# A change to a kernel

A Trainium2 kernel in Tile for eight cores. Each change is traced through the code before it is run; then its result is given, and at the end why.

## The inputs

From the reference program:

~~~python
D_MODEL = 1024
BATCH = 1
SEQ = 256
DEPTH = 1
CHUNK = 64
SB_BLOCK = 128
SB_HEADS = 8
SB_HEAD_DIM = 64
SB_WIDTH = SB_HEADS * SB_HEAD_DIM
RET_HEADS = 8
RET_QK_DIM = 64
RET_V_DIM = 128
RET_QK_WIDTH = RET_HEADS * RET_QK_DIM
RET_V_WIDTH = RET_HEADS * RET_V_DIM
IN_COLS = 3 * SB_WIDTH + 2 * RET_QK_WIDTH + 2 * RET_V_WIDTH
N_BRANCHES = 2
ROPE_BASE = 10000.0
N_GROUPS = 4
EXPERTS_PER_GROUP = 4
N_EXPERTS = N_GROUPS * EXPERTS_PER_GROUP
TOP_K_IN_GROUP = 2
D_FF_EXPERT = 512
EPS = 1e-6
kernel_name = "hybrid_stickbreak_retention_hmoe"
_drawn_inputs = setup_float32
def setup_float32(seed: int = 0) -> dict:
    key = jax.random.key(0)
    ks = jax.random.split(key, 20)
    f32 = jnp.float32
    def w(k, shape, fan_in):
        return jax.random.normal(k, shape, f32) * (fan_in ** -0.5)
    def gain(k, shape):
        return 1.0 + 0.02 * jax.random.normal(k, shape, f32)
    L = DEPTH
    return {
        "x": jax.random.normal(ks[0], (BATCH, SEQ, D_MODEL), f32),
        "norm_mix_g": gain(ks[1], (L, D_MODEL)),
        "w_in": w(ks[2], (L, D_MODEL, IN_COLS), D_MODEL),
        "w_gate": w(ks[3], (L, D_MODEL, N_BRANCHES * D_MODEL), D_MODEL),
        "b_gate": 0.02 * jax.random.normal(ks[4], (L, N_BRANCHES * D_MODEL), f32),
        "w_sb_out": w(ks[5], (L, SB_WIDTH, D_MODEL), SB_WIDTH),
        "w_ret_out": w(ks[6], (L, RET_V_WIDTH, D_MODEL), RET_V_WIDTH),
        "ret_norm_g": gain(ks[7], (L, RET_V_WIDTH)),
        "w_out": w(ks[8], (L, D_MODEL, D_MODEL), D_MODEL),
        "norm_ffn_g": gain(ks[9], (L, D_MODEL)),
        "w_group_router": w(ks[10], (L, D_MODEL, N_GROUPS), D_MODEL),
        "b_group_router": 0.01 * jax.random.normal(ks[11], (L, N_GROUPS), f32),
        "w_expert_router": w(ks[12], (L, D_MODEL, N_EXPERTS), D_MODEL),
        "b_expert_router": 0.01 * jax.random.normal(ks[13], (L, N_EXPERTS), f32),
        "w_exp_gate": w(ks[14], (L, N_EXPERTS, D_MODEL, D_FF_EXPERT), D_MODEL),
        "w_exp_up": w(ks[15], (L, N_EXPERTS, D_MODEL, D_FF_EXPERT), D_MODEL),
        "w_exp_down": w(ks[16], (L, N_EXPERTS, D_FF_EXPERT, D_MODEL), D_FF_EXPERT),
        "norm_final_g": gain(ks[17], (D_MODEL,)),
    }
def setup_float32(seed=0):
    import zlib
    import numpy as np
    out = dict(_drawn_inputs(seed))
    spreads = {}
    factors = {'b_gate': 4.699,
     'ret_norm_g': 22.508,
     'b_group_router': 32.787,
     'b_expert_router': 28.134,
     'norm_final_g': 8.255,
     'norm_ffn_g': 7.38}
    for name, (base, spread) in spreads.items():
        noise = np.random.default_rng([zlib.crc32(name.encode()), seed]).standard_normal(out[name].shape)
        drawn = base * np.exp(spread * noise) if base else spread * noise
        out[name] = __import__('jax').numpy.asarray(drawn.astype(out[name].dtype))
    for name, factor in factors.items():
        out[name] = (out[name] * factor).astype(out[name].dtype)
    return out
def setup_inputs():
    return {k: jnp.asarray(v).astype(jnp.bfloat16) for k, v in setup_float32(0).items()}
~~~

## The kernel

This version passes the check below. Parts that the changes do not touch are left out, as marked.

~~~python
import ml_dtypes
import numpy as np
import concourse.bass as bass
from concourse import mybir
F32 = mybir.dt.float32
F32R = mybir.dt.float32r
BF16 = mybir.dt.bfloat16
ALU = mybir.AluOpType
ACTF = mybir.ActivationFunctionType
AX = mybir.AxisListType
GROUPS = [list(range(8))]
EPS = 1e-6
# ... lines 13 to 29 left out
def _tables():
# ... lines 31 to 38 left out
    s = np.arange(256)[:, None]
    t = np.arange(256)[None, :]
    dist = np.where(s // 64 <= t // 64, np.abs(t - s), 1e9)
    swap = np.zeros((128, 128))
    for d in range(128):
        swap[d, (d + 64) % 128] = 1.0
    i = np.arange(128)
    b = {
        "nmask": np.where(i[:, None] < i[None, :], 0.0, -1e30),
        "ntri": np.where(i[:, None] >= i[None, :], -1.0, 0.0),
        "swap": swap,
        "dist": np.concatenate([dist[:128, :], dist[128:, 128:]], 1),
    }
    btab, bo = _pack(b, ml_dtypes.bfloat16)
    ident = np.ascontiguousarray(np.eye(128).astype(ml_dtypes.bfloat16))
    lg = np.log(1.0 - 2.0 ** (-5.0 - np.arange(8, dtype=np.float64))).astype(np.float32)
    lgt = np.ascontiguousarray(np.repeat(lg[:, None], 128, 1))
    i = np.arange(128)
    m = {
# ... lines 58 to 63 stand in the diff
    for c in range(8):
        hb[c, :, c % 2] = 1.0
    return ftab, fo, btab, bo, ident, lgt, mtab, mo, np.ascontiguousarray(hb)
def kernel(tc, ins, outs):
    nc = tc.nc
    PSUM = bass.MemoryType.PSUM
    ftab, fo, btab, bo, idt, lgt, mtab, mo, hbt = _tables()
    fdram = nc.inline_tensor(ftab, "ftab")
    bdram = nc.inline_tensor(btab, "btab")
    idram = nc.inline_tensor(idt, "idt")
# ... lines 74 to 93 stand in the diff
        def ld(dst, n, src, off):
            nc.sync.dma_start(w[:, :, dst:dst + n], src[:, :, bass.ds(spid * n + off, n)])
        ld(0, 64, win, 1536)
        ld(64, 64, win, 2048)
        ft = sb.tile([128, ftab.shape[1]], F32, name="ft")
        ld(128, 64, win, 0)
        ld(192, 64, win, 512)
# ... lines 101 to 109 stand in the diff
        nc.sync.dma_start(wrt[:], ins["w_ret_out"][0].rearrange("(h d) c -> d h c", d=128))
        wsb = sb.tile([128, 8, 128], BF16, name="wsb")
        for q in range(2):
            nc.sync.dma_start(wsb[q * 64:q * 64 + 64], ins["w_sb_out"][0].rearrange("(h d) c -> d h c", d=64))
        wof = sb.tile([128, 8, 1024], BF16, name="wof")
        wosrc = ins["w_out"][0].rearrange("(r p) c -> p r c", p=128)
# ... lines 116 to 118 left out
        def ld_out(q):
            nc.sync.dma_start(wof[:, 2 * q:2 * q + 2], wosrc[:, 2 * q:2 * q + 2])
        def ld_exp(u):
            q, k = divmod(u, 3)
            es = slice(q * 2, q * 2 + 2)
            if k == 0:
                nc.sync.dma_start(wg[:, es], ins["w_exp_gate"][0, es].rearrange("e (p j) f -> p e j f", j=8))
            elif k == 1:
                nc.sync.dma_start(wu[:, es], ins["w_exp_up"][0, es].rearrange("e (p j) f -> p e j f", j=8))
# ... lines 128 to 159 stand in the diff
        nc.vector.tensor_copy(gmixf[:], gmix[:])
        xT = sb.tile([128, 8, 256], F32R, name="xT")
        xv = x[:].rearrange("p t (k j) -> p t j k", j=8)
        xp = [bank(q, [128, 2, 256], BF16, name=f"xp{q}") for q in range(4)]
# ... lines 164 to 175 stand in the diff
        wsrc = w[:, :, 0:128].rearrange("p j (s h d) -> p j s h d", s=2, h=2)
# ... lines 177 to 195 stand in the diff
        qkp = bank(4, [128, 256], name="qkp")
        qrp = bank(6, [128, 256], name="qrp")
        feat(qkp[:], 0, 128)
        feat(qrp[:], 832, 128)
        rbp = bank(5, [128, 256], name="rbp")
        nc.tensor.matmul(rbp[:], onesr[:], diag[:].rearrange("p t n -> p (t n)"), start=True, stop=True)
        rb = sb.tile([128, 256], F32, name="rb")
        nc.scalar.copy(rb[:], rbp[:])
        dec = sb.tile([128, 384], F32, name="dec")
        nc.scalar.activation(dec[:], br("dist"), ACTF.Exp, scale=lg[:])
        t1 = sb.tile([128, 256], F32, name="t1")
        nc.vector.tensor_tensor(out=t1[:], in0=qkp[:], in1=fr("cos"), op=ALU.mult)
        t2 = sb.tile([128, 256], F32, name="t2")
        nc.vector.tensor_tensor(out=t2[:], in0=qrp[:], in1=fr("sin"), op=ALU.mult)
# ... lines 210 to 244 stand in the diff
        nc.scalar.activation(za[:], zp[:], ACTF.Abs)
        nc.scalar.activation(za[:], za[:], ACTF.Exp, scale=-1.0)
        nc.scalar.activation(za[:], za[:], ACTF.Ln, bias=1.0)
        tkp = bank(7, [128, 2, 256], name="tkp")
# ... lines 249 to 293 stand in the diff
        yrall = sb.tile([128, 8, 256], F32R, name="yrall", tag="yrhs")
        ld_out(0)
        with tc.collective(replica_groups=GROUPS, shared_outs=[ysall[:], yrall[:]], sems=2) as cc:
            r1, r2 = cc.sems
            i1 = cc.remote_dma_broadcast_einops(ysall[:], yssend[:], remote_sem=r1, repeat="R p f -> S p R f")
            i2 = cc.remote_dma_broadcast_einops(yrall[:], yrsend[:], remote_sem=r2, repeat="R p f -> S p R f")
            gate(wof[0:1, 2, 0:2])
            cc.wait_inc(r1, i1, acquire=[ysall[:]])
            cc.wait_inc(r2, i2, acquire=[yrall[:]])
# ... lines 303 to 305 left out
        nc.vector.tensor_copy(wr[:, :, 576:704], w[:, :, 576:704])
        nc.scalar.copy(wr[:, :, 704:832], w[:, :, 704:832])
        gp = bank(3, [128, 2, 256], name="gp")
        for s in range(2):
            feat(gp[:, s, :], 576 + s * 128, 128)
        gt = sb.tile([128, 2, 256], F32, name="gt", tag="sqgt")
# ... lines 312 to 355 stand in the diff
                nc.tensor.matmul(sbp[q][:], wsb[q * 64:q * 64 + 64, r, :], ysall[q * 64:q * 64 + 64, r, :], start=r == 0, stop=r == 7)
        rtp = bank(6, [128, 256], name="rtp")
# ... lines 358 to 362 left out
        for q in range(2):
            qs = slice(q * 128, q * 128 + 128)
            nc.vector.tensor_tensor(out=m1[:, qs], in0=sbp[q][:], in1=gt[:, 0, qs], op=ALU.mult)
        nc.vector.tensor_tensor(out=m2[:], in0=rtp[:], in1=gt[:, 1, :], op=ALU.mult)
        nc.vector.tensor_tensor(out=mix[:], in0=m1[:], in1=m2[:], op=ALU.add)
# ... lines 368 to 371 left out
        mall = sb.tile([128, 8, 64], BF16, name="mall")
        with tc.collective(replica_groups=GROUPS, shared_outs=[mall[:]], shared_ins=[msend[:]], sems=1) as cc:
            (recv,) = cc.sems
# ... lines 375 to 418 stand in the diff
        goff = sb.tile([32, 4], F32, name="goff")
        nc.vector.tensor_scalar(out=goff[:], in0=lo[:, 0:4], scalar1=gm[:], scalar2=-1e30, op0=ALU.is_lt, op1=ALU.mult)
        msk = sb.tile([32, 4, 4], F32, name="msk")
        nc.vector.tensor_tensor(out=msk[:], in0=lo[:, 4:20].rearrange("p (g e) -> p g e", g=4), in1=goff[:].unsqueeze(2).to_broadcast([32, 4, 4]), op=ALU.add)
# ... lines 423 to 426 left out
        nc.vector.tensor_scalar(out=nv1[:], in0=top[:, 0:1], scalar1=-1.0, scalar2=None, op0=ALU.mult)
        ee = sb.tile([32, 16], F32, name="ee")
        nc.scalar.activation(ee[:], mskf, ACTF.Exp, bias=nv1[:])
        cmb = sb.tile([32, 16], F32, name="cmb")
        s2 = sb.tile([32, 1], F32, name="s2")
        nc.vector.scalar_tensor_tensor(out=cmb[:], in0=mskf, scalar=top[:, 1:2], in1=ee[:], op0=ALU.is_ge, op1=ALU.mult, accum_out=s2[:])
# ... lines 433 to 453 stand in the diff
        nc.vector.scalar_tensor_tensor(out=own[:], in0=ctok[:, :, 8:16], scalar=hb[:, 1:2], in1=owt[:], op0=ALU.mult, op1=ALU.add)
        gmx = sb.tile([128, 2, 2], F32, name="gmx")
        nc.vector.tensor_reduce(out=gmx[:], in_=own[:].rearrange("p i (g e) -> p i g e", g=2), axis=AX.X, op=ALU.max)
        ind = sb.tile([128, 2, 2], BF16, name="ind")
# ... lines 458 to 465 stand in the diff
        nc.tensor.matmul(cump[:, 4:6], onesb[:], ind[:, 0, :], start=False, stop=False, skip_group_check=True)
        nc.tensor.matmul(cump[:, 4:6], onesb[:], ind[:, 1, :], start=False, stop=True, skip_group_check=True)
        slot = sb.tile([128, 2, 2], F32, name="slot")
        nc.vector.tensor_tensor(out=slot[:].rearrange("p i g -> p (i g)"), in0=cump[:, 0:4], in1=nind[:].rearrange("p i g -> p (i g)"), op=ALU.add)
# ... lines 470 to 476 stand in the diff
                for g in range(2):
                    nc.vector.tensor_scalar(out=P[:, i, g, :], in0=mr(it), scalar1=slot[:, i, g:g + 1], scalar2=None, op0=ALU.is_equal)
            hs = sb.tile([128, 8, 2, 128], BF16, name="hs", tag="yrhs")
            for b in range(4):
                gp_ = bank(b, [128, 2, 256], name="gp_")
                for k in range(2):
                    c = 2 * b + k
                    for i in range(2):
                        nc.tensor.matmul(gp_[:, k, :], htok[:, i, c * 128:c * 128 + 128], P[:, i, :, :].rearrange("p g n -> p (g n)"), start=i == 0, stop=i == 1)
                dst = hs[:, 2 * b:2 * b + 2].rearrange("p c g n -> p c (g n)")
                if b % 2:
                    nc.scalar.copy(dst, gp_[:])
# ... lines 489 to 495 stand in the diff
                        e = 4 * b + k
                        nc.tensor.matmul(cbp[:, k, :], own[:, i, e:e + 1].to_broadcast([128, 128]), P[:, i, b, :], start=i == 0, stop=i == 1)
                nc.scalar.copy(cb[:, 4 * b:4 * b + 4, :], cbp[:])
            ysb = sb.tile([128, 2, 1024], BF16, name="ysb", tag="wys")
            PT = sb.tile([128, 2, 256], BF16, name="PT")
            hid = [None] * 8
            yT = {}
            yg = {}
            def down(e):
                g = e // 4
                if e % 4 == 0:
                    yg[g] = [bank(2 * g + h_, [128, 512], name=f"yg{g}{h_}") for h_ in range(2)]
                for h_ in range(2):
                    nc.tensor.matmul(yg[g][h_][:], hid[e][:], wd[:, e, h_ * 512:h_ * 512 + 512], start=e % 4 == 0, stop=e % 4 == 3)
                if e % 4 == 3:
# ... lines 511 to 522 stand in the diff
                    gu = bank(4 + e % 2, [128, 2, 128], name="gu")
                    for u, wt_ in enumerate((wg, wu)):
                        for c in range(8):
                            nc.tensor.matmul(gu[:, u, :], wt_[:, e, c, :], hs[:, c, g, :], start=c == 0, stop=c == 7)
                    sl = sb.tile([128, 128], F32, name="sl", tag="sl", bufs=2)
                    nc.scalar.activation(sl[:], gu[:, 0, :], ACTF.Silu)
                    pu = sb.tile([128, 128], F32, name="pu", tag="pu", bufs=2)
# ... lines 530 to 535 stand in the diff
                        for i in range(2):
                            nc.tensor.transpose(ptp[:, g, i, :], P[:, i, g, :], identb)
                    nc.vector.tensor_copy(PT[:].rearrange("p g (i t) -> p g i t", i=2), ptp[:])
                if e > 0:
                    down(e - 1)
# ... lines 541 to 591 stand in the diff
~~~

## The check

Each version is built for the chip and then run in the instruction-level simulator with its race detector on. The run must end, and the outputs must be finite and agree with the reference within bounds. A version can fail by a data race, a semaphore race, a deadlock, NaN or inf, wrong values, a read of memory that it has not written, or a refusal by the build. The simulator fills memory that was never written with NaN and refuses most reads of bytes that still belong to an earlier tile. Tile gives a tile its slot at its first write; tiles of one tag take their slots in the order in which the code first writes them, while other ready work may be reordered; a deadlock over slots is found when the kernel is built.

## Change 1, to the kernel above

~~~diff
--- before.py
+++ after.py
@@ -58,6 +58,7 @@
         "tri": np.where(i[:, None] < i[None, :], 1.0, 0.0),
         "iota0": np.repeat(i[None, :], 128, 0),
         "iota1": np.repeat(i[None, :] + 128, 128, 0),
+        "bsum": np.where((i[:, None] % 16 == i[None, :] % 16) & (i[:, None] // 64 == i[None, :] // 64), 1.0, 0.0),
     }
     mtab, mo = _pack(m, ml_dtypes.bfloat16)
     hb = np.zeros((8, 128, 2), np.float32)
@@ -74,20 +75,20 @@
     mdram = nc.inline_tensor(mtab, "mtab")
     hdram = nc.inline_tensor(hbt, "hbt")
     ldram = nc.inline_tensor(lgt, "lgt")
-    ACT, DVE, PE, SP = (mybir.EngineType.Activation, mybir.EngineType.DVE, mybir.EngineType.PE, mybir.EngineType.SP)
-    with tc.tile_pool(name="sb", bufs=1) as sb, tc.tile_pool(name="ps", bufs=1, space=PSUM) as ps, tc.manual_schedule(engines={ACT, DVE, PE, SP}):
+    ACT, DVE, PE, SP, POOL = (mybir.EngineType.Activation, mybir.EngineType.DVE, mybir.EngineType.PE, mybir.EngineType.SP, mybir.EngineType.Pool)
+    with tc.tile_pool(name="sb", bufs=1) as sb, tc.tile_pool(name="ps", bufs=1, space=PSUM) as ps, tc.manual_schedule(engines={ACT, DVE, PE, SP, POOL}):
         def bank(i, shape, dt=F32, name=None):
             return ps.tile(shape, dt, tag=f"b{i}", name=name)
+        spid = nc.sync.partition_id()
         x = sb.tile([128, 2, 1024], BF16, name="x", tag="xh")
-        nc.sync.dma_start(x[:, 0, :], ins["x"][0, 0:128, :])
         identt = sb.tile([128, 128], BF16, name="identt")
+        nc.scalar.dma_start(x[:, 0, :], ins["x"][0, 0:128, :])
         nc.scalar.dma_start(identt[:], idram[:, :])
-        nc.sync.dma_start(x[:, 1, :], ins["x"][0, 128:256, :])
+        nc.scalar.dma_start(x[:, 1, :], ins["x"][0, 128:256, :])
         identb = identt[:]
         nc.scalar.preload_act_table_set(LNEXP)
         gmix = sb.tile([128, 8], BF16, name="gmix")
-        nc.scalar.dma_start(gmix[:], ins["norm_mix_g"][0].rearrange("(p j) -> p j", j=8))
-        spid = nc.sync.partition_id()
+        nc.gpsimd.dma_start(gmix[:], ins["norm_mix_g"][0].rearrange("(p j) -> p j", j=8))
         w = sb.tile([128, 8, 832], BF16, name="w", tag="wys")
         win = ins["w_in"][0].rearrange("(p j) c -> p j c", j=8)
         wga = ins["w_gate"][0].rearrange("(p j) c -> p j c", j=8)
@@ -101,9 +102,9 @@
         nc.sync.dma_start(ft[:], fdram[:, :])
         bt = sb.tile([128, btab.shape[1]], BF16, name="bt")
         nc.sync.dma_start(bt[:], bdram[:, :])
+        ld(320, 128, win, 2560)
+        ld(256, 64, win, 1024)
         ld(448, 128, win, 3584)
-        ld(256, 64, win, 1024)
-        ld(320, 128, win, 2560)
         ld(576, 128, wga, 0)
         ld(704, 128, wga, 1024)
         wrt = sb.tile([128, 8, 128], BF16, name="wrt")
@@ -128,32 +129,37 @@
             else:
                 nc.sync.dma_start(wd[:, es], ins["w_exp_down"][0, es].rearrange("e f n -> f e n"))
         def gate(ap):
-            tc.keep_in_program_order(nc.gpsimd.memset(ap, 0.0))
-        ones = sb.tile([128, 128], F32, name="ones")
-        nc.gpsimd.memset(ones[:], 1.0)
-        onesr = sb.tile([128, 128], F32R, name="onesr")
-        nc.gpsimd.tensor_copy(onesr[:], ones[:])
-        epst = sb.tile([128, 1], F32, name="epst")
-        nc.vector.memset(epst[:], EPS)
-        warm = sb.tile([128, 256], BF16, name="warm")
-        nc.vector.memset(warm[:], 0.0)
-        nones = sb.tile([128, 128], BF16, name="nones")
-        nc.vector.memset(nones[:], -1.0)
+            nc.gpsimd.memset(ap, 0.0)
         gpid = nc.gpsimd.partition_id()
         lg = sb.tile([128, 1], F32, name="lg")
         nc.gpsimd.dma_start(lg[:], ldram[bass.ds(gpid, 1), :].rearrange("a p -> p a"))
         gro = sb.tile([128, 1], BF16, name="gro")
         nc.gpsimd.dma_start(gro[:], ins["ret_norm_g"][0, bass.ds(gpid * 128, 128)].rearrange("(p a) -> p a", a=1))
-        onesm = sb.tile([128, 128], F32R, name="onesm")
+        bg = sb.tile([128, 2], BF16, name="bg")
+        for sec in range(2):
+            nc.gpsimd.dma_start(bg[:, sec:sec + 1], ins["b_gate"][0, bass.ds(gpid * 128 + sec * 1024, 128)].rearrange("(p a) -> p a", a=1))
+        warm = sb.tile([128, 512], BF16, name="warm")
+        nc.vector.memset(warm[:], 0.0)
+        epst = sb.tile([128, 1], F32, name="epst")
+        nc.vector.memset(epst[:], EPS)
+        ones = sb.tile([128, 128], F32, name="ones")
+        nc.vector.memset(ones[:], 1.0)
+        onesr = sb.tile([128, 128], F32R, name="onesr")
+        nc.vector.tensor_copy(onesr[:], ones[:])
         onesv = sb.tile([128, 128], F32R, name="onesv")
         nc.vector.tensor_scalar(out=onesv[:], in0=ones[:], scalar1=1.0 / 128, scalar2=None, op0=ALU.mult)
-        nc.vector.tensor_scalar(out=onesm[:], in0=ones[:], scalar1=1.0 / 1024, scalar2=None, op0=ALU.mult)
+        nones = sb.tile([128, 128], BF16, name="nones")
+        nc.vector.memset(nones[:], -1.0)
+        onesb = sb.tile([128, 128], BF16, name="onesb")
+        nc.vector.memset(onesb[:], 1.0)
+        def keep_warm(b, n):
+            wup = bank(b, [128, 512], name="wup")
+            for _ in range(n):
+                nc.tensor.matmul(wup[:], warm[:, 0:128], warm[:], start=True, stop=True)
         fr = lambda k: ft[:, fo[k][0]:fo[k][1]]
         br = lambda k: bt[:, bo[k][0]:bo[k][1]]
         mr = lambda k: mt[:, mo[k][0]:mo[k][1]]
-        wup = bank(7, [128, 256], name="wup")
-        for i in range(14):
-            nc.tensor.matmul(wup[:], warm[:, 0:128], warm[:], start=True, stop=True)
+        keep_warm(7, 5)
         sqs = sb.tile([128, 1024], BF16, name="sqs", tag="sqgt")
         ss = sb.tile([128, 2], F32, name="ss")
         gmixf = sb.tile([128, 8], F32, name="gmixf")
@@ -164,12 +170,13 @@
         for t in range(2):
             for j in range(8):
                 nc.tensor.transpose(xp[j // 2][:, j % 2, t * 128:(t + 1) * 128], xv[:, t, j, :], identb)
-        nc.scalar.activation(sqs[:], x[:, 0, :], ACTF.Square, accum_out=ss[:, 0:1])
-        for q in range(3):
+        for t in range(2):
+            nc.scalar.activation(sqs[:], x[:, t, :], ACTF.Square, accum_out=ss[:, t:t + 1])
+        for q in range(2):
             nc.vector.tensor_tensor(out=xT[:, 2 * q:2 * q + 2, :], in0=xp[q][:], in1=gmixf[:, 2 * q:2 * q + 2].unsqueeze(2).to_broadcast([128, 2, 256]), op=ALU.mult)
-        for j in range(2):
-            nc.scalar.activation(xT[:, 6 + j, :], xp[3][:, j, :], ACTF.Copy, scale=gmixf[:, 6 + j:7 + j])
-        nc.scalar.activation(sqs[:], x[:, 1, :], ACTF.Square, accum_out=ss[:, 1:2])
+        nc.vector.tensor_scalar(out=xT[:, 4, :], in0=xp[2][:, 0, :], scalar1=gmixf[:, 4:5], scalar2=None, op0=ALU.mult)
+        for j in range(5, 8):
+            nc.scalar.activation(xT[:, j, :], xp[j // 2][:, j % 2, :], ACTF.Copy, scale=gmixf[:, j:j + 1])
         rstd = sb.tile([128, 2], F32, name="rstd")
         rstd2 = sb.tile([128, 2], F32, name="rstd2")
         wr = sb.tile([128, 8, 960], F32R, name="wr", tag="big")
@@ -177,19 +184,37 @@
         wdst = wr[:, :, 832:960].rearrange("p j (s h d) -> p j s h d", s=2, h=2)
         for s in range(2):
             nc.vector.tensor_copy(wr[:, :, s * 64:s * 64 + 64], w[:, :, s * 64:s * 64 + 64])
-        for s in range(2):
-            nc.gpsimd.tensor_copy(wdst[:, :, s, 1, :], wsrc[:, :, s, 0, :])
-            nc.scalar.activation(wdst[:, :, s, 0, :], wsrc[:, :, s, 1, :], ACTF.Copy, scale=-1.0)
-        swapr = sb.tile([128, 128], F32R, name="swapr")
-        nc.gpsimd.tensor_copy(swapr[:], br("swap"))
         nc.scalar.activation(rstd[:], ss[:], ACTF.Ln, scale=1.0 / 1024, bias=epst[:])
         nc.scalar.activation(rstd2[:], rstd[:], ACTF.Exp, scale=-1.0)
         nc.scalar.activation(rstd[:], rstd[:], ACTF.Exp, scale=-0.5)
+        for s in range(2):
+            nc.vector.tensor_copy(wdst[:, :, s, 1, :], wsrc[:, :, s, 0, :])
+            nc.scalar.activation(wdst[:, :, s, 0, :], wsrc[:, :, s, 1, :], ACTF.Copy, scale=-1.0)
         diag = sb.tile([128, 2, 128], F32R, name="diag")
         for t in range(2):
             nc.vector.tensor_scalar(out=diag[:, t, :], in0=identb, scalar1=rstd[:, t:t + 1], scalar2=None, op0=ALU.mult)
         nc.scalar.activation(wr[:, :, 128:192], w[:, :, 128:192], ACTF.Copy, scale=0.125)
         nc.vector.tensor_copy(wr[:, :, 192:256], w[:, :, 192:256])
+        swapr = sb.tile([128, 128], F32R, name="swapr")
+        nc.gpsimd.tensor_copy(swapr[:], br("swap"))
+        xo = sb.tile([32, 1024], BF16, name="xo")
+        nc.gpsimd.dma_start(xo[:], ins["x"][0, bass.ds(gpid * 32, 32), :])
+        gffn = sb.tile([128, 8], BF16, name="gffn")
+        nc.gpsimd.dma_start(gffn[:], ins["norm_ffn_g"][0].rearrange("(p j) -> p j", j=8))
+        wrb = sb.tile([128, 8, 20], BF16, name="wrb")
+        nc.gpsimd.dma_start(wrb[:, :, 0:4], ins["w_group_router"][0].rearrange("(p j) c -> p j c", j=8))
+        nc.gpsimd.dma_start(wrb[:, :, 4:20], ins["w_expert_router"][0].rearrange("(p j) c -> p j c", j=8))
+        rbb = sb.tile([32, 20], BF16, name="rbb")
+        nc.gpsimd.dma_start(rbb[:, 0:4], ins["b_group_router"][0:1, :].partition_broadcast(32))
+        nc.gpsimd.dma_start(rbb[:, 4:20], ins["b_expert_router"][0:1, :].partition_broadcast(32))
+        grof = sb.tile([128, 1], F32, name="grof")
+        nc.gpsimd.tensor_copy(grof[:], gro[:])
+        bgf = sb.tile([128, 2], F32, name="bgf")
+        nc.gpsimd.tensor_copy(bgf[:], bg[:])
+        wrf = sb.tile([128, 8, 20], F32, name="wrf")
+        nc.gpsimd.tensor_copy(wrf[:], wrb[:])
+        gffnf = sb.tile([128, 8], F32, name="gffnf")
+        nc.gpsimd.tensor_copy(gffnf[:], gffn[:])
         def feat(out, lo, n):
             for j in range(8):
                 nc.tensor.matmul(out, wr[:, j, lo:lo + n], xT[:, j, :], start=j == 0, stop=j == 7)
@@ -210,35 +235,28 @@
         qkr = sb.tile([128, 256], F32R, name="qkr")
         nc.vector.tensor_tensor(out=qkr[:], in0=t1[:], in1=t2[:], op=ALU.add)
         decr = sb.tile([128, 384], F32, name="decr")
-        nc.gpsimd.tensor_tensor(out=decr[:, 0:256], in0=dec[:, 0:256], in1=rb[:], op=ALU.mult)
-        nc.gpsimd.tensor_tensor(out=decr[:, 256:384], in0=dec[:, 256:384], in1=rb[:, 128:256], op=ALU.mult)
         skp = bank(0, [64, 2, 256], name="skp")
         feat(skp[:, 0, :], 128, 64)
-        feat(skp[:, 1, :], 192, 64)
         swp = bank(1, [128, 256], name="swp")
         nc.tensor.matmul(swp[:], swapr[:], qkr[:], start=True, stop=True)
+        feat(skp[:, 1, :], 192, 64)
         krs = sb.tile([64, 256], F32R, name="krs")
         nc.scalar.copy(krs[:], swp[0:64, :])
-        nc.vector.tensor_copy(wr[:, :, 448:512], w[:, :, 448:512])
-        nc.scalar.copy(wr[:, :, 512:576], w[:, :, 512:576])
-        sk = sb.tile([64, 2, 256], BF16, name="sk")
-        nc.vector.tensor_tensor(out=sk[:], in0=skp[:], in1=rb[0:64, :].unsqueeze(1).to_broadcast([64, 2, 256]), op=ALU.mult)
-        rgp = bank(3, [128, 256], name="rgp")
-        feat(rgp[:], 448, 128)
+        nc.vector.tensor_tensor(out=decr[:, 0:256], in0=dec[:, 0:256], in1=rb[:], op=ALU.mult)
+        nc.vector.tensor_tensor(out=decr[:, 256:384], in0=dec[:, 256:384], in1=rb[:, 128:256], op=ALU.mult)
         scp = bank(4, [128, 384], name="scp")
         nc.tensor.matmul(scp[:, 0:256], krs[:, 0:128], qkr[0:64, :], start=True, stop=True)
         nc.tensor.matmul(scp[:, 256:384], krs[:, 128:256], qkr[0:64, 128:256], start=True, stop=True)
+        sk = sb.tile([64, 2, 256], BF16, name="sk")
+        nc.vector.tensor_tensor(out=sk[:], in0=skp[:], in1=rb[0:64, :].unsqueeze(1).to_broadcast([64, 2, 256]), op=ALU.mult)
+        nc.vector.tensor_copy(wr[:, :, 320:384], w[:, :, 320:384])
+        nc.scalar.copy(wr[:, :, 384:448], w[:, :, 384:448])
+        nc.vector.tensor_copy(wr[:, :, 256:320], w[:, :, 256:320])
         zp = bank(2, [128, 384], name="zp")
         nc.tensor.matmul(zp[:, 0:256], sk[:, 1, 0:128], sk[:, 0, :], start=True, stop=False, skip_group_check=True)
         nc.tensor.matmul(zp[:, 256:384], sk[:, 1, 128:256], sk[:, 0, 128:256], start=False, stop=False, skip_group_check=True)
         nc.tensor.matmul(zp[:, 0:128], identb, br("nmask"), start=False, stop=False, skip_group_check=True)
         nc.tensor.matmul(zp[:, 256:384], identb, br("nmask"), start=False, stop=True, skip_group_check=True)
-        nc.vector.tensor_copy(wr[:, :, 256:320], w[:, :, 256:320])
-        nc.vector.tensor_copy(wr[:, :, 320:448], w[:, :, 320:448])
-        rgs = sb.tile([128, 256], F32, name="rgs")
-        nc.vector.tensor_tensor(out=rgs[:], in0=rgp[:], in1=rb[:], op=ALU.mult)
-        rgc = sb.tile([128, 256], F32, name="rgc")
-        nc.vector.tensor_scalar(out=rgc[:], in0=rgs[:], scalar1=-80.0, scalar2=None, op0=ALU.max)
         sT = sb.tile([128, 384], F32R, name="sT")
         nc.vector.tensor_tensor(out=sT[:], in0=scp[:], in1=decr[:], op=ALU.mult)
         za = sb.tile([128, 384], F32, name="za")
@@ -249,45 +267,51 @@
         for t in range(2):
             for j in range(8):
                 nc.tensor.matmul(tkp[:, t, :], xT[:, j, t * 128:(t + 1) * 128], wr[:, j, 192:448], start=j == 0, stop=j == 7)
-        nc.scalar.activation(rgc[:], rgc[:], ACTF.Exp, scale=-1.0)
-        nc.scalar.activation(rgc[:], rgc[:], ACTF.Ln, bias=1.0)
         spt = sb.tile([128, 384], BF16, name="spt")
         nc.vector.scalar_tensor_tensor(out=spt[:], in0=zp[:], scalar=0.0, in1=za[:], op0=ALU.max, op1=ALU.add)
-        nc.scalar.activation(rgc[:], rgc[:], ACTF.Exp, scale=-1.0)
+        nc.vector.tensor_copy(wr[:, :, 448:512], w[:, :, 448:512])
+        nc.scalar.copy(wr[:, :, 512:576], w[:, :, 512:576])
         vr = sb.tile([128, 2, 128], F32R, name="vr")
         vs = sb.tile([128, 2, 64], BF16, name="vs")
-        grof = sb.tile([128, 1], F32, name="grof")
-        nc.gpsimd.tensor_copy(grof[:], gro[:])
         sil = sb.tile([128, 256], F32, name="sil")
-        nc.scalar.activation(vr[:, 0, :], tkp[:, 0, 128:256], ACTF.Copy, scale=rstd2[:, 0:1])
-        nc.vector.tensor_scalar(out=vr[:, 1, :], in0=tkp[:, 1, 128:256], scalar1=rstd2[:, 1:2], scalar2=None, op0=ALU.mult)
-        nc.vector.scalar_tensor_tensor(out=sil[:], in0=rgs[:], scalar=grof[:], in1=rgc[:], op0=ALU.mult, op1=ALU.mult)
+        rgp = bank(3, [128, 256], name="rgp")
+        nc.tensor.matmul(zp[:, :], br("ntri"), spt[:], start=False, stop=False, skip_group_check=True)
+        nc.tensor.matmul(zp[:, 128:256], nones[:], spt[:, 256:384], start=False, stop=True, skip_group_check=True)
+        feat(rgp[:], 448, 128)
+        nc.vector.tensor_scalar(out=vr[:, 0, :], in0=tkp[:, 0, 128:256], scalar1=rstd2[:, 0:1], scalar2=None, op0=ALU.mult)
+        nc.scalar.activation(vr[:, 1, :], tkp[:, 1, 128:256], ACTF.Copy, scale=rstd2[:, 1:2])
+        wt = sb.tile([128, 384], BF16, name="wt")
+        nc.scalar.activation(wt[:], zp[:], ACTF.Exp)
         for t in range(2):
             nc.vector.tensor_scalar(out=vs[:, t, :], in0=tkp[:, t, 64:128], scalar1=rstd[:, t:t + 1], scalar2=None, op0=ALU.mult)
-        nc.tensor.matmul(zp[:, :], br("ntri"), spt[:], start=False, stop=False, skip_group_check=True)
-        nc.tensor.matmul(zp[:, 128:256], nones[:], spt[:, 256:384], start=False, stop=True, skip_group_check=True)
         yp = bank(5, [128, 256], name="yp")
         nc.tensor.matmul(yp[:], vr[:, 0, :], sT[:, 0:256], start=True, stop=False, skip_group_check=True)
         nc.tensor.matmul(yp[:, 128:256], vr[:, 1, :], sT[:, 256:384], start=False, stop=True, skip_group_check=True)
-        wt = sb.tile([128, 384], BF16, name="wt")
-        ysq = sb.tile([128, 256], F32R, name="ysq")
-        nc.scalar.activation(ysq[:], yp[:], ACTF.Square)
-        nc.scalar.activation(wt[:], zp[:], ACTF.Exp)
-        yu = sb.tile([128, 256], F32, name="yu")
-        nc.vector.tensor_tensor(out=yu[:], in0=yp[:], in1=sil[:], op=ALU.mult)
-        msp = bank(6, [128, 256], name="msp")
-        nc.tensor.matmul(msp[:], onesv[:], ysq[:], start=True, stop=True)
-        ysc = sb.tile([128, 256], F32, name="ysc")
-        nc.scalar.activation(ysc[:], msp[:], ACTF.Ln, bias=epst[:])
-        nc.scalar.activation(ysc[:], ysc[:], ACTF.Exp, scale=-0.5)
         ysp = bank(0, [128, 128], name="ysp")
         ysp2 = bank(1, [128, 128], name="ysp2")
         nc.tensor.matmul(ysp[0:64, :], vs[:, 0, :], wt[:, 0:128], start=True, stop=True)
         nc.tensor.matmul(ysp2[64:128, :], vs[:, 0, :], wt[:, 128:256], start=True, stop=False)
         nc.tensor.matmul(ysp2[64:128, :], vs[:, 1, :], wt[:, 256:384], start=False, stop=True)
+        ysq = sb.tile([128, 256], F32R, name="ysq")
+        nc.scalar.activation(ysq[:], yp[:], ACTF.Square)
+        rgs = sb.tile([128, 256], F32, name="rgs")
+        nc.vector.tensor_tensor(out=rgs[:], in0=rgp[:], in1=rb[:], op=ALU.mult)
+        rgc = sb.tile([128, 256], F32, name="rgc")
+        nc.vector.tensor_scalar(out=rgc[:], in0=rgs[:], scalar1=-80.0, scalar2=None, op0=ALU.max)
+        nc.scalar.activation(rgc[:], rgc[:], ACTF.Exp, scale=-1.0)
+        nc.scalar.activation(rgc[:], rgc[:], ACTF.Ln, bias=1.0)
+        nc.scalar.activation(rgc[:], rgc[:], ACTF.Exp, scale=-1.0)
+        msp = bank(6, [128, 256], name="msp")
+        nc.tensor.matmul(msp[:], onesv[:], ysq[:], start=True, stop=True)
         yssend = sb.tile([128, 128], BF16, name="yssend")
         nc.vector.tensor_copy(yssend[0:64, :], ysp[0:64, :])
         nc.vector.tensor_copy(yssend[64:128, :], ysp2[64:128, :])
+        ysc = sb.tile([128, 256], F32, name="ysc")
+        nc.scalar.activation(ysc[:], msp[:], ACTF.Ln, bias=epst[:])
+        nc.scalar.activation(ysc[:], ysc[:], ACTF.Exp, scale=-0.5)
+        yu = sb.tile([128, 256], F32, name="yu")
+        nc.vector.scalar_tensor_tensor(out=sil[:], in0=rgs[:], scalar=grof[:], in1=rgc[:], op0=ALU.mult, op1=ALU.mult)
+        nc.vector.tensor_tensor(out=yu[:], in0=yp[:], in1=sil[:], op=ALU.mult)
         yrsend = sb.tile([128, 256], F32R, name="yrsend")
         nc.vector.tensor_tensor(out=yrsend[:], in0=yu[:], in1=ysc[:], op=ALU.mult)
         ysall = sb.tile([128, 8, 128], BF16, name="ysall")
@@ -312,44 +336,23 @@
         wrtr = sb.tile([128, 8, 128], F32R, name="wrtr")
         nc.vector.tensor_copy(wrtr[:], wrt[:])
         nc.vector.tensor_tensor(out=gt[:], in0=gp[:], in1=rb[:].unsqueeze(1).to_broadcast([128, 2, 256]), op=ALU.mult)
-        bg = sb.tile([128, 2], BF16, name="bg")
-        for sec in range(2):
-            nc.gpsimd.dma_start(bg[:, sec:sec + 1], ins["b_gate"][0, bass.ds(gpid * 128 + sec * 1024, 128)].rearrange("(p a) -> p a", a=1))
-        xo = sb.tile([32, 1024], BF16, name="xo")
-        nc.gpsimd.dma_start(xo[:], ins["x"][0, bass.ds(gpid * 32, 32), :])
-        gffn = sb.tile([128, 8], BF16, name="gffn")
-        nc.gpsimd.dma_start(gffn[:], ins["norm_ffn_g"][0].rearrange("(p j) -> p j", j=8))
-        gfin = sb.tile([128, 8], BF16, name="gfin")
-        nc.gpsimd.dma_start(gfin[:], ins["norm_final_g"].rearrange("(p j) -> p j", j=8))
-        wrb = sb.tile([128, 8, 20], BF16, name="wrb")
-        nc.gpsimd.dma_start(wrb[:, :, 0:4], ins["w_group_router"][0].rearrange("(p j) c -> p j c", j=8))
-        nc.gpsimd.dma_start(wrb[:, :, 4:20], ins["w_expert_router"][0].rearrange("(p j) c -> p j c", j=8))
-        rbb = sb.tile([32, 20], BF16, name="rbb")
-        nc.gpsimd.dma_start(rbb[:, 0:4], ins["b_group_router"][0:1, :].partition_broadcast(32))
-        nc.gpsimd.dma_start(rbb[:, 4:20], ins["b_expert_router"][0:1, :].partition_broadcast(32))
         mt = sb.tile([128, mtab.shape[1]], BF16, name="mt")
         nc.gpsimd.dma_start(mt[:], mdram[:, :])
         hb = sb.tile([128, 2], F32, name="hb")
         nc.gpsimd.dma_start(hb[:], hdram[bass.ds(gpid, 1), :, :].rearrange("a p k -> p (a k)"))
-        bgf = sb.tile([128, 2], F32, name="bgf")
-        nc.gpsimd.tensor_copy(bgf[:], bg[:])
+        idf = sb.tile([128, 128], F32, name="idf")
+        nc.gpsimd.tensor_copy(idf[:], identb)
         for s in range(2):
             nc.vector.tensor_scalar(out=gt[:, s, :], in0=gt[:, s, :], scalar1=bgf[:, s:s + 1], scalar2=-80.0, op0=ALU.add, op1=ALU.max)
         nc.scalar.activation(gt[:], gt[:], ACTF.Exp, scale=-1.0)
         nc.scalar.activation(gt[:], gt[:], ACTF.Ln, bias=1.0)
         nc.scalar.activation(gt[:], gt[:], ACTF.Exp, scale=-1.0)
-        idf = sb.tile([32, 32], F32, name="idf")
-        nc.gpsimd.tensor_copy(idf[:], identt[0:32, 0:32])
         xop = bank(7, [128, 8, 32], BF16, name="xop")
         xov = xo[:].rearrange("t (k j) -> t j k", j=8)
         for j in range(8):
             nc.tensor.transpose(xop[:, j, :], xov[:, j, :], identb[0:32, 0:32])
-        xoT = sb.tile([128, 8, 32], F32, name="xoT")
+        xoT = sb.tile([128, 8, 32], BF16, name="xoT")
         nc.scalar.copy(xoT[:], xop[:])
-        wrf = sb.tile([128, 8, 20], F32, name="wrf")
-        nc.gpsimd.tensor_copy(wrf[:], wrb[:])
-        gffnf = sb.tile([128, 8], F32, name="gffnf")
-        nc.gpsimd.tensor_copy(gffnf[:], gffn[:])
         sbp = [bank(2 - q, [128, 128], name=f"sbp{q}") for q in range(2)]
         for r in range(8):
             for q in range(2):
@@ -375,44 +378,46 @@
             inc = cc.remote_dma_broadcast_einops(mall[:], msend[:].rearrange("p s v t -> p s (v t)"), remote_sem=recv, rearrange="R P S F -> S P R F")
             gate(wu[0:1, 0, 0, 0:2])
             cc.wait_inc(recv, inc, acquire=[mall[:]], acquire_for_writing=[msend[:]])
+        gfb = sb.tile([128, 256], BF16, name="gfb")
+        for k in range(8):
+            nc.gpsimd.dma_start(gfb[k * 16:k * 16 + 16, :], ins["norm_final_g"].rearrange("(a k) -> a k", a=4)[k % 4:k % 4 + 1, :].partition_broadcast(16))
+        bsum = sb.tile([128, 128], F32, name="bsum")
+        nc.gpsimd.tensor_copy(bsum[:], mr("bsum"))
         for u in range(1, 6):
             ld_exp(u)
-        hp = bank(4, [128, 8, 2, 32], name="hp")
+        keep_warm(5, 8)
+        hp = bank(4, [128, 8, 32], name="hp")
+        nc.tensor.matmul(hp[:].rearrange("p c t -> p (c t)"), identb, xoT[:].rearrange("p c t -> p (c t)"), start=True, stop=False, skip_group_check=True)
         for c in range(8):
             for r in range(8):
-                nc.tensor.matmul(hp[:, c].rearrange("p v t -> p (v t)"), wof[:, r, :].rearrange("p (k j) -> p j k", j=8)[:, c, :], mall[:, r, :], start=r == 0, stop=r == 7)
-        h = sb.tile([128, 8, 32], F32, name="h")
-        hf_ = h[:].rearrange("p c t -> p (c t)")
-        nc.vector.tensor_tensor(out=h[:], in0=hp[:, :, 0, :], in1=xoT[:], op=ALU.add)
-        nc.vector.tensor_tensor(out=h[:], in0=h[:], in1=hp[:, :, 1, :], op=ALU.add)
-        hsq = sb.tile([128, 8, 32], F32R, name="hsq")
-        nc.scalar.activation(hsq[:], h[:], ACTF.Square)
-        ssp = bank(5, [128, 32], name="ssp")
-        for c in range(8):
-            nc.tensor.matmul(ssp[:], onesm[:], hsq[:, c, :], start=c == 0, stop=c == 7)
-        hrst = sb.tile([128, 32], F32, name="hrst")
-        nc.scalar.activation(hrst[:], ssp[:], ACTF.Ln, scale=1.0, bias=epst[:])
-        nc.scalar.activation(hrst[:], hrst[:], ACTF.Exp, scale=-0.5)
+                for v in range(2):
+                    nc.tensor.matmul(hp[:, c, :], wof[:, r, :].rearrange("p (k j) -> p j k", j=8)[:, c, :], mall[:, r, v * 32:v * 32 + 32], start=False, stop=r == 7, skip_group_check=True)
         hg = sb.tile([128, 8, 32], F32, name="hg")
-        nc.vector.tensor_tensor(out=hg[:], in0=h[:], in1=gffnf[:].unsqueeze(2).to_broadcast([128, 8, 32]), op=ALU.mult)
-        hn = sb.tile([128, 8, 32], F32, name="hn")
-        nc.vector.tensor_tensor(out=hn[:], in0=hg[:], in1=hrst[:].unsqueeze(1).to_broadcast([128, 8, 32]), op=ALU.mult)
-        hsnd = sb.tile([128, 8, 32], BF16, name="hsnd")
-        nc.scalar.copy(hsnd[:], hn[:])
+        nc.vector.tensor_tensor(out=hg[:], in0=hp[:], in1=gffnf[:].unsqueeze(2).to_broadcast([128, 8, 32]), op=ALU.mult)
+        hsq = sb.tile([128, 8, 32], F32, name="hsq")
+        nc.scalar.activation(hsq[:], hp[:], ACTF.Square)
+        hgb = sb.tile([128, 8, 32], BF16, name="hgb")
+        nc.scalar.copy(hgb[:], hg[:])
         lgp = bank(6, [32, 20], name="lgp")
         for c in range(8):
-            nc.tensor.matmul(lgp[:], hn[:, c, :], wrf[:, c, :], start=c == 0, stop=c == 7)
+            nc.tensor.matmul(lgp[:], hg[:, c, :], wrf[:, c, :], start=c == 0, stop=c == 7)
+        ssp = bank(5, [32, 1], name="ssp")
+        for c in range(8):
+            nc.tensor.matmul(ssp[:], hsq[:, c, :], ones[:, 0:1], start=c == 0, stop=c == 7)
         htp = bank(7, [32, 8, 128], BF16, name="htp")
         for c in range(8):
-            nc.tensor.transpose(htp[:, c, :], hsnd[:, c, :], identb)
-        hts = sb.tile([32, 1024], BF16, name="hts")
+            nc.tensor.transpose(htp[:, c, :], hgb[:, c, :], identb)
+        hrst = sb.tile([32, 1], F32, name="hrst")
+        nc.scalar.activation(hrst[:], ssp[:], ACTF.Ln, scale=1.0 / 1024, bias=epst[0:32, :])
+        nc.scalar.activation(hrst[:], hrst[:], ACTF.Exp, scale=-0.5)
         lo = sb.tile([32, 20], F32, name="lo")
-        nc.vector.tensor_tensor(out=lo[:], in0=lgp[:], in1=rbb[:], op=ALU.add)
+        nc.vector.scalar_tensor_tensor(out=lo[:], in0=lgp[:], scalar=hrst[:], in1=rbb[:], op0=ALU.mult, op1=ALU.add)
+        hts = sb.tile([32, 8, 128], BF16, name="hts")
+        nc.scalar.activation(hts[:], htp[:], ACTF.Copy, scale=hrst[:])
         gm = sb.tile([32, 1], F32, name="gm")
         nc.vector.tensor_reduce(out=gm[:], in_=lo[:, 0:4], axis=AX.X, op=ALU.max)
         ngm = sb.tile([32, 1], F32, name="ngm")
         nc.vector.tensor_scalar(out=ngm[:], in0=gm[:], scalar1=-1.0, scalar2=None, op0=ALU.mult)
-        nc.scalar.copy(hts[:].rearrange("t (c k) -> t c k", c=8), htp[:])
         ge = sb.tile([32, 4], F32, name="ge")
         gs = sb.tile([32, 1], F32, name="gs")
         nc.scalar.activation(ge[:], lo[:, 0:4], ACTF.Exp, bias=ngm[:], accum_out=gs[:])
@@ -433,21 +438,33 @@
         den = sb.tile([32, 1], F32, name="den")
         nc.vector.tensor_tensor(out=den[:], in0=s2[:], in1=gs[:], op=ALU.mult)
         nc.vector.reciprocal(den[:], den[:])
-        nc.vector.tensor_scalar(out=cmb[:], in0=cmb[:], scalar1=den[:], scalar2=None, op0=ALU.mult)
         cmbb = sb.tile([32, 16], BF16, name="cmbb")
-        nc.vector.tensor_copy(cmbb[:], cmb[:])
+        nc.vector.tensor_scalar(out=cmbb[:], in0=cmb[:], scalar1=den[:], scalar2=None, op0=ALU.mult)
         nc.scalar.preload_act_table_set("silu_and_others")
         htok = sb.tile([128, 2, 1024], BF16, name="htok", tag="xh")
         ctok = sb.tile([128, 2, 16], BF16, name="ctok")
         with tc.collective(replica_groups=GROUPS, shared_outs=[htok[:], ctok[:]], sems=2) as cc:
             r1, r2 = cc.sems
-            inc1 = cc.remote_dma_broadcast_einops(htok[:], hts[:], remote_sem=r1, repeat="R (i p) f -> S (R p) i f", sizes={"i": 2})
+            inc1 = cc.remote_dma_broadcast_einops(htok[:], hts[:].rearrange("t c k -> t (c k)"), remote_sem=r1, repeat="R (i p) f -> S (R p) i f", sizes={"i": 2})
             inc2 = cc.remote_dma_broadcast_einops(ctok[:], cmbb[:], remote_sem=r2, repeat="R (i p) f -> S (R p) i f", sizes={"i": 2})
             gate(wg[0:1, 4, 0, 0:2])
             cc.wait_inc(r1, inc1, acquire=[htok[:]])
             cc.wait_inc(r2, inc2, acquire=[ctok[:]])
         for u in range(6, 12):
             ld_exp(u)
+        h = sb.tile([128, 8, 32], F32, name="h")
+        nc.scalar.copy(h[:], hp[:])
+        htm = sb.tile([32, 1024], F32, name="htm")
+        for b in range(2):
+            hmp = bank(b, [32, 4, 128], name="hmp")
+            for k in range(4):
+                nc.tensor.transpose(hmp[:, k, :], h[:, 4 * b + k, :], idf[:])
+            nc.scalar.copy(htm[:].rearrange("t (k j) -> t j k", j=8)[:, 4 * b:4 * b + 4, :], hmp[:])
+        keep_warm(2, 8)
+        hres = sb.tile([128, 256], F32, name="hres")
+        for k in range(8):
+            i, q = divmod(k, 4)
+            nc.gpsimd.dma_start(hres[k * 16:k * 16 + 16, :], htm[i * 16:i * 16 + 16, q * 256:q * 256 + 256])
         own = sb.tile([128, 2, 8], BF16, name="own")
         owt = sb.tile([128, 2, 8], F32, name="owt")
         nc.vector.tensor_scalar(out=owt[:], in0=ctok[:, :, 0:8], scalar1=hb[:, 0:1], scalar2=None, op0=ALU.mult)
@@ -458,8 +475,6 @@
         nc.vector.tensor_scalar(out=ind[:], in0=gmx[:], scalar1=0.0, scalar2=None, op0=ALU.is_gt)
         nind = sb.tile([128, 2, 2], F32, name="nind")
         nc.vector.tensor_scalar(out=nind[:], in0=gmx[:], scalar1=0.0, scalar2=1000.0, op0=ALU.is_le, op1=ALU.mult)
-        onesb = sb.tile([128, 128], BF16, name="onesb")
-        nc.gpsimd.memset(onesb[:], 1.0)
         cump = bank(6, [128, 6], name="cump")
         nc.tensor.matmul(cump[:, 0:4], mr("tri"), ind[:].rearrange("p i g -> p (i g)"), start=True, stop=False, skip_group_check=True)
         nc.tensor.matmul(cump[:, 2:4], onesb[:], ind[:, 0, :], start=False, stop=True, skip_group_check=True)
@@ -470,7 +485,8 @@
         cnt = sb.tile([128, 2], F32, name="cnt")
         nc.scalar.copy(cnt[:], cump[:, 4:6])
         ovf = sb.tile([1, 1], mybir.dt.int32, name="ovf")
-        ysend = sb.tile([128, 8, 8, 2, 16], BF16, name="ysend")
+        over = []
+        ysend = sb.tile([128, 2, 1024], BF16, name="ysend")
         def moe_pass(it, first):
             P = sb.tile([128, 2, 2, 128], BF16, name="P")
             for i in range(2):
@@ -489,7 +505,7 @@
                 else:
                     nc.vector.tensor_copy(dst, gp_[:])
             cb = sb.tile([128, 8, 128], BF16, name="cb")
-            for b in range(2):
+            def combine(b):
                 cbp = bank(6 + b, [128, 4, 128], name="cbp")
                 for k in range(4):
                     for i in range(2):
@@ -511,12 +527,11 @@
                     nc.vector.tensor_copy(ysb[:, g, 0:512], yg[g][0][:])
                     nc.scalar.copy(ysb[:, g, 512:1024], yg[g][1][:])
             def unperm(g):
-                yv = ysb[:, g, :].rearrange("p (k j) -> p j k", j=8)
-                for q in range(4):
-                    if g == 0:
-                        yT[q] = bank((6, 7, 0, 1)[q], [128, 2, 2, 8, 16], name=f"yT{q}")
-                    for k in range(2):
-                        nc.tensor.matmul(yT[q][:, k].rearrange("p i r t -> p (i r t)"), yv[:, 2 * q + k, :], PT[:, g, :], start=(g == 0 and k == 0), stop=g == 1, skip_group_check=True)
+                for i in range(2):
+                    for h_ in range(2):
+                        if g == 0:
+                            yT[i, h_] = bank((6, 7, 0, 1)[2 * i + h_], [128, 512], name=f"yT{i}{h_}")
+                        nc.tensor.matmul(yT[i, h_][:], PT[:, g, i * 128:i * 128 + 128], ysb[:, g, h_ * 512:h_ * 512 + 512], start=g == 0, stop=g == 1)
             for e in range(9):
                 if e < 8:
                     g = e // 4
@@ -530,6 +545,13 @@
                     nc.vector.tensor_tensor(out=pu[:], in0=gu[:, 1, :], in1=sl[:], op=ALU.mult)
                     hid[e] = sb.tile([128, 128], BF16, name="hd", tag="hd", bufs=3)
                     nc.vector.tensor_tensor(out=hid[e][:], in0=pu[:], in1=cb[:, e, :], op=ALU.mult)
+                if e < 2:
+                    combine(e)
+                if e == 4 and first:
+                    nc.vector.tensor_scalar(out=cnt[:], in0=cnt[:], scalar1=128.5, scalar2=None, op0=ALU.is_gt)
+                    nc.vector.tensor_tensor(out=ovf[:], in0=cnt[0:1, 0:1], in1=cnt[0:1, 1:2], op=ALU.max)
+                if e == 6 and first:
+                    over.append(nc.values_load(ovf[0:1, 0:1], min_val=0, max_val=1))
                 if e == 2:
                     ptp = bank(6, [128, 2, 2, 128], BF16, name="ptp")
                     for g in range(2):
@@ -541,51 +563,43 @@
                 if e == 6:
                     unperm(0)
             unperm(1)
-            for q in range(4):
-                for k in range(2):
-                    src = yT[q][:, k].rearrange("p i r t -> p r i t")
-                    dst = ysend[:, :, 2 * q + k]
+            for i in range(2):
+                for h_ in range(2):
+                    dst = ysend[:, i, h_ * 512:h_ * 512 + 512]
                     if not first:
-                        nc.vector.tensor_tensor(out=dst, in0=src, in1=dst, op=ALU.add)
-                    elif q % 2:
-                        nc.scalar.copy(dst, src)
+                        nc.vector.tensor_tensor(out=dst, in0=yT[i, h_][:], in1=dst, op=ALU.add)
+                    elif h_:
+                        nc.scalar.copy(dst, yT[i, h_][:])
                     else:
-                        nc.vector.tensor_copy(dst, src)
+                        nc.vector.tensor_copy(dst, yT[i, h_][:])
         moe_pass("iota0", True)
-        nc.vector.tensor_scalar(out=cnt[:], in0=cnt[:], scalar1=128.5, scalar2=None, op0=ALU.is_gt)
-        nc.vector.tensor_tensor(out=ovf[:], in0=cnt[0:1, 0:1], in1=cnt[0:1, 1:2], op=ALU.max)
-        over = nc.values_load(ovf[0:1, 0:1], min_val=0, max_val=1)
-        with tc.If(over > 0):
+        with tc.If(over[0] > 0):
             moe_pass("iota1", False)
         nc.scalar.preload_act_table_set(LNEXP)
         yred = sb.tile([128, 256], BF16, name="yred")
         with tc.collective(replica_groups=GROUPS, shared_outs=[yred[:]], shared_ins=[ysend[:]], sems=1) as cc:
             (recv,) = cc.sems
-            inc = cc.remote_dma_broadcast_einops(yred[:], ysend[:].rearrange("p s c i t -> p s (c i t)"), remote_sem=recv, reduce="R p S f -> S p f", op=ALU.add)
+            inc = cc.remote_dma_broadcast_einops(yred[:], ysend[:].rearrange("p i n -> p (i n)"), remote_sem=recv, reduce="R (S p) (k f) -> S (k p) f", sizes={"k": 8}, op=ALU.add)
             cc.wait_inc(recv, inc, acquire=[yred[:]], acquire_for_writing=[ysend[:]])
-        o = sb.tile([128, 8, 32], F32, name="o")
-        of_ = o[:].rearrange("p c t -> p (c t)")
-        nc.vector.tensor_tensor(out=of_, in0=hf_, in1=yred[:], op=ALU.add)
-        osq = sb.tile([128, 8, 32], F32R, name="osq")
-        nc.scalar.activation(osq[:], o[:], ACTF.Square)
-        osp = bank(4, [128, 32], name="osp")
-        for c in range(8):
-            nc.tensor.matmul(osp[:], onesm[:], osq[:, c, :], start=c == 0, stop=c == 7)
-        orst = sb.tile([128, 32], F32, name="orst")
-        nc.scalar.activation(orst[:], osp[:], ACTF.Ln, scale=1.0, bias=epst[:])
+        o = sb.tile([128, 256], F32, name="o")
+        nc.vector.tensor_tensor(out=o[:], in0=hres[:], in1=yred[:], op=ALU.add)
+        osq = sb.tile([128, 256], BF16, name="osq")
+        oss = sb.tile([128, 1], F32, name="oss")
+        nc.scalar.activation(osq[:], o[:], ACTF.Square, accum_out=oss[:])
+        og = sb.tile([128, 256], F32, name="og")
+        nc.vector.tensor_tensor(out=og[:], in0=o[:], in1=gfb[:], op=ALU.mult)
+        osp = bank(4, [128, 1], name="osp")
+        nc.tensor.matmul(osp[:], bsum[:], oss[:], start=True, stop=True)
+        orst = sb.tile([128, 1], F32, name="orst")
+        nc.scalar.activation(orst[:], osp[:], ACTF.Ln, scale=1.0 / 1024, bias=epst[:])
         nc.scalar.activation(orst[:], orst[:], ACTF.Exp, scale=-0.5)
-        og = sb.tile([128, 8, 32], F32, name="og")
-        nc.vector.tensor_tensor(out=og[:], in0=o[:], in1=gfin[:].unsqueeze(2).to_broadcast([128, 8, 32]), op=ALU.mult)
-        ob = sb.tile([128, 8, 32], BF16, name="ob")
-        nc.vector.tensor_tensor(out=ob[:], in0=og[:], in1=orst[:].unsqueeze(1).to_broadcast([128, 8, 32]), op=ALU.mult)
-        otp = bank(5, [32, 8, 128], BF16, name="otp")
-        for c in range(8):
-            nc.tensor.transpose(otp[:, c, :], ob[:, c, :], identb)
-        fo_ = sb.tile([32, 1024], BF16, name="fo_")
-        nc.vector.tensor_copy(fo_[:].rearrange("t (k j) -> t j k", j=8), otp[:])
-        fall = sb.tile([32, 8, 1024], BF16, name="fall", tag="big")
+        ob = sb.tile([128, 256], BF16, name="ob")
+        nc.vector.tensor_scalar(out=ob[:], in0=og[:], scalar1=orst[:], scalar2=None, op0=ALU.mult)
+        fall = sb.tile([128, 2, 1024], BF16, name="fall", tag="big")
         with tc.collective(replica_groups=GROUPS, shared_outs=[fall[:]], sems=1) as cc:
             (recv,) = cc.sems
-            inc = cc.remote_dma_broadcast_einops(fall[:], fo_[:], remote_sem=recv, repeat="R p f -> S p R f")
+            inc = cc.remote_dma_broadcast_einops(fall[:].rearrange("p i (q f) -> p (i q) f", q=4), ob[:], remote_sem=recv, repeat="R (k p) f -> S (R p) k f", sizes={"k": 8})
             cc.wait_inc(recv, inc, acquire=[fall[:]])
-        nc.sync.dma_start(outs[0][0].rearrange("(r t) n -> t r n", t=32), fall[:])
+        ov = outs[0][0].rearrange("(r i t) n -> i r t n", i=2, t=16)
+        for i in range(2):
+            (nc.scalar if i else nc.sync).dma_start(ov[i], fall[:, i, :])
~~~

### Trace

**Step 1. The hunks in order.**
- Table: `bsum` joins `mtab`.
- Setup: POOL joins the manual schedule; `x` moves to the ACT queue and `gmix` to Pool; `spid` is read earlier; three `ld` calls are reordered.
- Constants: `ones`, `onesr`, `nones` and `onesb` are on DVE; `keep_warm` writes `wup` in banks 7, 5 and 2; `onesm` goes.
- Front: Square and xT copies are redistributed; small loads and Pool casts move up.
- Attention: `decr` moves to DVE; `rgp` (bank 3), its gate chain and `sil` come later.
- `idf` becomes [128,128], `xoT` BF16.
- FFN head: `hp` is [128,8,32] in bank 4; `hrst` becomes [32,1]; `gfb` and `bsum` are new.
- `h`, `htm`, `hmp` (banks 0, 1) and `hres` are added after the second gather.
- `moe_pass`: `combine(b)` becomes a function called in the loop; `yT` is [128,512] per (i, h_); `ovf` and `values_load` move inside.
- Tail: new layouts for `ysend`, `yred`, `o`, `fall` and the output.

**Step 2. Are the moved constants written before use?** `onesr` follows `memset(ones[:], 1.0)` on DVE; `rbp` reads it later. `onesb` is set in the constants block and read only in `cump`. The removed `onesm` had two readers, `ssp` and `osp`; they now use `ones[:, 0:1]` and `bsum`. No name is left without a writer.

**Step 3. Does the reordered front feed each matmul?** `wr[:,192:256]` is cast before `feat(skp[:, 1, :], 192, 64)`. Columns 256:320, 320:384 and 384:448 are cast before the `tkp` matmuls that read 192:448. Columns 448:576 are cast before `feat(rgp[:], 448, 128)`. `grof` is cast from `gro` on Pool well before `sil`. `sil` now precedes `yu` in the text, and `rgc` gets its three activations before `sil`. This part holds.

**Step 4. Does `hp` accumulate correctly?** It occupies 8*32*4 = 1024 bytes, inside one bank. The first matmul has `start=True` over all 256 columns and writes identity times `xoT`. For c=0, r=0, v=0 the product then adds to columns 0:32 with `start=False`; v=1 adds `mall[:, 0, 32:64]` to the same columns; c=7, r=7, v=1 ends the last columns. The Trainium skill's PSUM page says that a matmul without the first flag adds where the bit is set, and the opening matmul set every bit. No second start occurs there, so the sums are right.

**Step 5. Is the late normalisation the same arithmetic?** `ssp[32,1]` is `hsq` transposed times a column of ones, scaled by 1/1024 in the Ln. `lo = lgp*hrst + rbb`, with `hrst` per token on 32 partitions. `hts` is scaled by `hrst` likewise. The RMS factor commutes with the linear router product, so the values agree.

**Step 6. Do the residual and reduced layouts match?** Token 32R+16i+p lies in `htok` at partition 16R+p, index i. `ysend` keeps it there. The reduce `"R (S p) (k f) -> S (k p) f"` with k=8 gives partition 16k+p, with k = 4i+q and 256 features each. For k=0, `hres[0:16]` takes `htm[0:16, 0:256]`; for k=5, `hres[80:96]` takes `htm[16:32, 256:512]`; for k=7, `hres[112:128]` takes `htm[16:32, 768:1024]`. `gfb` uses row k%4 = q. `bsum` joins partitions equal modulo 16 within the same half of 64, which is one token's four quarters. They agree.

**Step 7. PSUM banks around the late transposes.** `hmp` is [32,4,128] F32, 2048 bytes, one bank each. `h` is copied from `hp` before `gu = bank(4 + e % 2)` takes bank 4, so that tile's last reader is earlier in the text. `cbp` takes bank 6 at e=0 and 7 at e=1; `ptp` takes bank 6 at e=2, after `combine(0)`'s copy; `unperm(0)` takes 6, 7, 0 and 1 at e=6, after `yg[0]` in banks 0 and 1 was copied out by `down(3)` at e=4. No cycle shows.

**Step 8. Is `cb` written before each expert reads it?** The old text ran `for b in range(2):` ahead of the expert loop, so both halves of `cb` were filled. The new text defines `def combine(b):`, which ends in `nc.scalar.copy(cb[:, 4 * b:4 * b + 4, :], cbp[:])`. A definition emits nothing. The only call is `if e < 2:` / `combine(e)`, and it stands after `nc.vector.tensor_tensor(out=hid[e][:], in0=pu[:], in1=cb[:, e, :], op=ALU.mult)`.

Trips by hand:
- e=0: `gu`, `sl` and `pu` are formed, then `hid[0] = pu * cb[:, 0, :]` is traced. No instruction has written `cb`. Afterwards `combine(0)` writes `cb[:, 0:4, :]`.
- e=1: reads `cb[:, 1, :]`, written at trip 0; then `combine(1)` writes `cb[:, 4:8, :]`.
- e=4: reads `cb[:, 4, :]`, written at trip 1.
- e=7: reads `cb[:, 7, :]`, also written.

Only e=0 is uncovered, but there it is certain.

**Step 9. Could ordering rescue trip 0?** Dependencies follow the traced order. The multiply comes first, so the later ScalarE copy is a write after a read: it waits for the multiply, not the reverse. `cb = sb.tile([128, 8, 128], BF16, name="cb")` is a fresh tile with no earlier writer, and a tile gets a slot at its first write, which lies behind the read. The read therefore meets a tile without contents: either the tool refuses that read or it yields the NaN fill. Under the NaN fill, `hid[0]` would flow through `down(0)` into `yg[0]` and on to every output.

**Step 10. Remaining places.** `cnt` is turned into a flag at e=4, after its copy from `cump`; `ovf` is loaded at e=6, and `over[0]` exists before `tc.If`. The second pass has `first` false and appends nothing. `ov[i]` is [8,16,1024] against `fall[:, i, :]` of [128,1024]: the element order agrees, (r t) against (R p), and whether the builder wants equal ranks is not shown. POOL's program order puts the `hres` DMAs behind the gates, and their input `htm` depends only on earlier work.

**Step 11. Weighing.** The certain fault is `cb[:, 0, :]` read by `hid[0]` before `combine(0)`, on every schedule and every core. The rank difference in the output DMA is only possible. NaN would be the consequence of the same read, and a builder's complaint about it would still be about unwritten memory. The forecast is a failure by a read of memory never written.

Verdict before the run: it reads memory that it has not written, or goes out of bounds (chance of passing: 4 in 100).

### Result

The version read memory that it had not written, or went out of bounds.

~~~text
concourse.bass_interp.WorkerFailure: Worker process crashed during simulation: 1 (exit code 1), 2 (exit code 1), 3 (exit code 1), 4 (exit code 1), 5 (exit code 1), 6 (exit code 1), 7 (exit code 1), 8 (exit code 1)
Worker 1 raised RuntimeError: Attempt to read data for sbuf tensor cb_801 (id: 117) accessed memory that's uninitialized
(The other workers' errors are in this exception's `raised`, and on stderr.)
~~~

## Trying a fix

Step 8 found it. The message's unwritten `cb_801`, sbuf id 117, is `cb`, read in trip 0's `hid[e]` multiply before `combine(0)`. The repair must supply each half of `cb` before its first reader; calling `combine(e)` just ahead of that multiply keeps the call inside the loop.

~~~diff
--- before.py
+++ after.py
@@ -544,8 +544,8 @@
                     pu = sb.tile([128, 128], F32, name="pu", tag="pu", bufs=2)
                     nc.vector.tensor_tensor(out=pu[:], in0=gu[:, 1, :], in1=sl[:], op=ALU.mult)
+                    if e < 2:
+                        combine(e)
                     hid[e] = sb.tile([128, 128], BF16, name="hd", tag="hd", bufs=3)
                     nc.vector.tensor_tensor(out=hid[e][:], in0=pu[:], in1=cb[:, e, :], op=ALU.mult)
-                if e < 2:
-                    combine(e)
                 if e == 4 and first:
                     nc.vector.tensor_scalar(out=cnt[:], in0=cnt[:], scalar1=128.5, scalar2=None, op0=ALU.is_gt)
~~~

Trip 0 now writes `cb[:, 0:4, :]` before `hid[0]` reads it, and trip 1 fills the other half before trip 4. Banks 6 and 7 keep their order of tenants, `ptp` still follows `combine(0)`, and no tile grows. The copy depends on `own` and `P` only, so no cycle arises. The remaining risk is a second fault hidden behind the crash, in the reworked tail, the overflow flag or the rounding of `hgb`; the layouts traced there agree. Chance of passing: 85 in 100.

The patched version passed the check.

The run met no further unwritten read in what it executed, and its outputs agreed with the reference in the simulator; whether it took the arm under `with tc.If(over[0] > 0):` is not shown; the patched version was not run on a chip. The patch cures the fault and gives up no part of the change. By the code, the call could also stand straight after the `gu` matmuls. "The copy depends on `own` and `P` only" is false: `cbp` also waits for the earlier tenants of banks 6 and 7.

## Why change 1 failed

The rule comes from the message and from the check's text: a DVE read of SBUF bytes that nothing has written is refused. Before the change, the loop `for b in range(2):` filled all of `cb` ahead of the expert loop and so protected the multiply.

A chip would be harmed (not run): the code orders the read first, so expert 0's hidden values would be scaled by whatever those SBUF bytes held.

The trace in hindsight. The forecast was right. Steps 8 and 9 decided it and hold: the trips run by hand show e=0 as the one uncovered trip, and the traced order forbids a rescue. Step 9 left open refusal or NaN; the message settles refusal.

Step 10 left open whether the builder takes `ov[i]` against `fall[:, i, :]` with unequal ranks. It was a doubt, not a second fault: the patched version keeps those lines and passed. That pass also bears out the layouts of step 6 and the absence of a bank cycle in step 7, within the simulator.

To carry over. When a block that fills a tile is turned into a function called inside the loop that reads the tile, run the trips by hand, the first one included: the call that fills a part must stand before the first read of that part, because Tile takes dependencies in the order in which the code writes them.
